# A change to a kernel

A Trainium2 kernel in Tile. Each change is traced through the code before it is run; then its result is given, and at the end why.

## The inputs

From the reference program:

~~~python
D_MODEL = 1024
BATCH = 1
SEQ = 256
DEPTH = 1
ATT_HEADS = 8
ATT_HEAD_DIM = D_MODEL // ATT_HEADS
ATT_WIDTH = ATT_HEADS * ATT_HEAD_DIM
MOBA_BLOCK = 256
MOBA_TOPK = 3
Q_CHUNK = 16
REL_BUCKETS = 32
REL_MAX_DIST = 128
ML_HEADS = 4
ML_HEAD_DIM = D_MODEL // ML_HEADS
ML_WIDTH = ML_HEADS * ML_HEAD_DIM
ML_CHUNK = 64
CONV_WIDTH = 4
EPS = 1e-6
NEG_INF = -1e30
SPLIT = [ATT_WIDTH] * 4 + [ML_WIDTH] * 5 + [ML_HEADS, ML_HEADS] + [D_MODEL, D_MODEL]
D_IN = sum(SPLIT)
SPLIT_IDX = tuple(int(i) for i in np.cumsum(SPLIT)[:-1])
kernel_name = 'moba_mlstm_gated_hybrid'
_drawn_inputs = setup_inputs
def setup_inputs(seed: int = 0) -> dict:
    key = jax.random.key(seed)
    ks = jax.random.split(key, 18)
    f32 = jnp.float32
    def nrm(k, shape, s):
        return jax.random.normal(k, shape, f32) * s
    D = D_MODEL
    return {
        'x': nrm(ks[0], (BATCH, SEQ, D), 1.0),
        'c': nrm(ks[1], (BATCH, D), 1.0),
        'w_ada': nrm(ks[2], (DEPTH, D, 3 * D), 0.5 * D ** -0.5),
        'b_ada': nrm(ks[3], (DEPTH, 3 * D), 0.02),
        'norm_w': 1.0 + nrm(ks[4], (DEPTH, D), 0.02),
        'w_in': nrm(ks[5], (DEPTH, D, D_IN), D ** -0.5),
        'q_norm_w': 1.0 + nrm(ks[6], (DEPTH, ATT_HEAD_DIM), 0.02),
        'k_norm_w': 1.0 + nrm(ks[7], (DEPTH, ATT_HEAD_DIM), 0.02),
        'rel_bias': nrm(ks[8], (REL_BUCKETS, ATT_HEADS), 0.5),
        'conv_w': nrm(ks[9], (DEPTH, CONV_WIDTH, 2 * ML_WIDTH), CONV_WIDTH ** -0.5),
        'conv_b': nrm(ks[10], (DEPTH, 2 * ML_WIDTH), 0.02),
        'b_igate': nrm(ks[11], (DEPTH, ML_HEADS), 0.1),
        'b_fgate': jnp.linspace(3.0, 6.0, ML_HEADS, dtype=f32)[None, :] + nrm(ks[12], (DEPTH, ML_HEADS), 0.1),
        'ml_norm_w': 1.0 + nrm(ks[13], (DEPTH, ML_WIDTH), 0.02),
        'w_att_proj': nrm(ks[14], (DEPTH, ATT_WIDTH, D), ATT_WIDTH ** -0.5),
        'w_ml_proj': nrm(ks[15], (DEPTH, ML_WIDTH, D), ML_WIDTH ** -0.5),
        'w_out': nrm(ks[16], (DEPTH, D, D), D ** -0.5),
    }
def setup_inputs(seed=0):
    import zlib
    import numpy as np
    out = dict(_drawn_inputs(seed))
    spreads = {}
    factors = {'b_ada': 3.751,
     'norm_w': 8.0,
     'q_norm_w': 8.0,
     'k_norm_w': 8.0,
     'rel_bias': 2.821,
     'conv_b': 8.0,
     'b_igate': 8.0,
     'ml_norm_w': 8.0}
    for name, (base, spread) in spreads.items():
        noise = np.random.default_rng([zlib.crc32(name.encode()), seed]).standard_normal(out[name].shape)
        drawn = base * np.exp(spread * noise) if base else spread * noise
        out[name] = __import__('jax').numpy.asarray(drawn.astype(out[name].dtype))
    for name, factor in factors.items():
        out[name] = (out[name] * factor).astype(out[name].dtype)
    return out
~~~

## The kernel

This version passes the check below. Parts that the changes do not touch are left out, as marked.

~~~python
import math
from contextlib import ExitStack
import concourse.bass as bass
import concourse.tile as tile
from concourse import mybir
from concourse._compat import with_exitstack
from concourse.masks import make_identity
F32 = mybir.dt.float32
F32R = mybir.dt.float32r
AF = mybir.ActivationFunctionType
OP = mybir.AluOpType
AX = mybir.AxisListType
D = 1024
S = 256
KT = 8
AH, AD = 8, 128
MH, MD = 4, 256
EPS = 1e-6
NEG = -1e30
BUCKETS = 32
RING, WS_AT = 1152, 80
COL = dict(qa=0, ka=1024, va=2048, za=3072, qm=4096, km=5120, vm=6144, zm=7168, om=8192,
           ig=9216, fg=9220, ga=9224, gm=10248)
D_IN = 11272
P_NW, P_SH, P_SC, P_GT, NPRM = 0, 8, 16, 24, 32
# ... lines 26 to 31 left out
WARM = 1
KX = 248
NR = 1536 + KX + 8
def rel_bucket_starts():
    first, ratio = BUCKETS // 2, math.log(128 / (BUCKETS // 2))
    out = []
    for dist in range(S):
        if dist < first:
            out.append(dist)
        else:
            out.append(min(first + int(math.log(dist / first) / ratio * (BUCKETS - first) + 1e-9),
                           BUCKETS - 1))
    return out
@with_exitstack
def tile_hybrid(ctx: ExitStack, tc: tile.TileContext, x, c, params, params2, rel_t, w_row, ada_mod, ada_gate,
                w_in, w_att_proj, w_ml_proj, w_out, out):
    nc = tc.nc
    PS = bass.MemoryType.PSUM
# ... lines 50 to 55 left out
    consts = ctx.enter_context(tc.tile_pool(name="consts", bufs=1))
    rawp = ctx.enter_context(tc.tile_pool(name="rawp", bufs=6))
    dram = ctx.enter_context(tc.tile_pool(name="dram", bufs=1, space=bass.MemoryType.DRAM))
    ctx.enter_context(tc.manual_schedule())
    ident = consts.tile([128, 128], F32, name="ident")
    ones = consts.tile([128, 128], F32, name="ones")
    prm = consts.tile([128, NPRM], F32, name="prm")
    prm2 = consts.tile([128, NPRM2], F32, name="prm2")
    relT = consts.tile([AH, BUCKETS], F32, name="relT")
    rvec = consts.tile([AH, 384], F32, name="rvec")
    hTh = consts.tile([128, KT, S], F32R, name="hTh")
    hTl = consts.tile([128, KT, S], F32R, name="hTl")
    Ab = consts.tile([128, KT], F32, name="Ab")
    Bb = consts.tile([128, KT], F32, name="Bb")
    b1 = consts.tile([128, KT], F32, name="b1")
    mhalf = consts.tile([128, 16], F32, name="mhalf")
    qns = consts.tile([128, 1], F32, name="qns")
    ssx = consts.tile([128, 2], F32, name="ssx")
    rsx = consts.tile([128, 2], F32, name="rsx")
    rvd = dram.tile([32, AH, 384], F32, name="rvd")
    bgt = prm2[:36, P_G:P_G + 1]
    p1 = ExitStack()
    ph = p1.enter_context(tc.tile_pool(name="ph1", bufs=1, reuse_waits="tile"))
    pp = p1.enter_context(tc.tile_pool(name="ps1", bufs=1, space=PS))
    xt = ph.tile([128, 2, D], F32, name="xt")
    xnT = ph.tile([128, KT, S], F32, name="xnT")
# ... lines 82 to 91 left out
    adat, wrow, wsp, hf = {}, {}, {}, {}
    def load_ada(k):
        t = ph.tile([128, 2, D], F32, name="adat", bufs=4)
        for s in (1, 0):
            nc.sync.dma_start(t[:, s], ada_mod[k, s])
        adat[k] = t
    def load_row(k):
        t = rawp.tile([128, 2048], F32, name="raw")
        for c0, c1 in ((0, 512), (512, NR)) if k < 4 else ((0, NR),):
            nc.sync.dma_start(t[:, c0:c1], w_row[k, :, c0:c1])
        wrow[k] = t
    def modulation(k):
        kc = slice(k, k + 1)
        for s, m, b, r in ((1, prm[:, P_NW + k:P_NW + k + 1], b1[:, kc], Ab), (0, 1.0, prm[:, P_SH + k:P_SH + k + 1], Bb)):
            nc.vector.tensor_tensor_reduce(sq[:, 1], adat[k][:, s], cb, m, b, OP.mult, OP.add, r[:, kc])
    sums = {}
    def modulation_sum(k, s):
        if s:
            sums[k] = ph.tile([128, 2], F32, name="sums", bufs=2)
        nc.vector.tensor_tensor_reduce(sq[:, 1], adat[k][:, s], cb, 1.0, 0.0, OP.mult, OP.add, sums[k][:, s:s + 1])
    def modulation_scale(k):
        kc = slice(k, k + 1)
        nc.scalar.activation(Ab[:, kc], sums[k][:, 1:2], AF.Identity, scale=prm[:, P_NW + k:P_NW + k + 1], bias=b1[:, kc])
    def modulation_shift(k):
        kc = slice(k, k + 1)
        nc.scalar.activation(Bb[:, kc], sums[k][:, 0:1], AF.Identity, bias=prm[:, P_SH + k:P_SH + k + 1])
    def modulate(k, parts="ij"):
        kc = slice(k, k + 1)
        if "i" in parts:
            nc.scalar.activation(hTh[:, k], xnT[:, k], AF.Identity, scale=Ab[:, kc], bias=Bb[:, kc])
        if "j" not in parts:
            return
        hf[k] = ph.tile([128, S], F32, name="hf", bufs=2)
        nc.scalar.activation(hf[k], xnT[:, k], AF.Identity, scale=Ab[:, kc], bias=Bb[:, kc])
    def modulate_low(k):
        nc.vector.tensor_tensor(hTl[:, k], hf[k], hTh[:, k].bitcast(F32), op=OP.subtract)
    def split_hi(k, c0, c1, copy=nc.scalar.copy):
        if k not in wsp:
            wsp[k] = (ph.tile([128, NR], F32R, name="wrh", bufs=3), ph.tile([128, NR], F32R, name="wrl", bufs=3))
        copy(wsp[k][0][:, c0:c1], wrow[k][:, c0:c1])
    def split_low(k, e, c0, c1):
        h, l = wsp[k]
        cs = slice(c0, c1)
        e.tensor_tensor(l[:, cs], wrow[k][:, cs], h[:, cs].bitcast(F32), op=OP.subtract)
    def mm_row(k, ch, passes=(0, 1, 2)):
        h, l = wsp[k]
        n = 512 if ch < 3 else NR - 1536
        cs = slice(ch * 512, ch * 512 + n)
        ops = ((hTh, h), (hTl, h), (hTh, l)) if ch else ((hTh, h), (hTh, l), (hTl, h))
        for i in passes:
            a, b = ops[i]
            for t in range(2):
                nc.tensor.matmul(pm[ch][:, t], a[:, k, t * 128:(t + 1) * 128], b[:, cs],
                                 start=k == 0 and i == 0 and (ch < 3 or t == 0),
                                 stop=k == KT - 1 and i == 2 and (ch < 3 or t == 1), skip_group_check=ch == 3)
    lp = [0]
    def next_loads(n):
        while n and lp[0] < len(P1_LOADS):
            (load_ada if P1_LOADS[lp[0]][0] == "A" else load_row)(int(P1_LOADS[lp[0]][1]))
            lp[0] += 1
            n -= 1
    next_loads(4)
    diag = ph.tile([128, 2, 128], F32, name="diag")
    sq = ph.tile([128, 2, D], F32, name="sq")
    cb = ph.tile([128, D], F32, name="cb")
    pp.tile([128, 512], F32, name="aux1")
    pp.tile([128, 1024], F32, name="pm1")
    pp.tile([128, 512], F32, name="pg")
    pw = pp.tile([128, 2, 512], F32, name="warm", tag="pm0")
    def keep_clock(n):
        for _ in range(n):
            nc.tensor.matmul(pw[:, 0, 0:128], ident, ident, start=True, stop=True)
    keep_clock(WARM)
    pc = [pp.tile([128, 512], F32, name="pc0", tag="pg"), pp.tile([128, D], F32, name="pc1", tag="pm2")]
    for n in range(2):
        nc.tensor.matmul(pc[n][:, 0:512], ones[0:1, :], crow[:, n * 512:(n + 1) * 512], start=True, stop=True)
    def root(t):
        nc.gpsimd.tensor_tensor(rsx[:, t:t + 1], ssx[:, t:t + 1], mhalf[:, 0:1], op=OP.pow)
    nc.vector.tensor_tensor_reduce(sq[:, 0], xt[:, 0], xt[:, 0], 1.0 / D, EPS, OP.mult, OP.add, ssx[:, 0:1])
    root(0)
    nc.scalar.activation(sq[:, 1], xt[:, 1], AF.Square, scale=1.0 / 32, accum_out=ssx[:, 1:2])
    nc.gpsimd.tensor_scalar(ssx[:, 1:2], ssx[:, 1:2], EPS, None, op0=OP.add)
    root(1)
    for n in range(2):
        nc.vector.tensor_copy(cb[:, n * 512:(n + 1) * 512], pc[n][:, 0:512])
    nc.vector.scalar_tensor_tensor(b1, prm[:, P_SC:P_SC + 8], 1.0, prm[:, P_NW:P_NW + 8], op0=OP.add, op1=OP.mult)
    for t in range(2):
        nc.scalar.activation(diag[:, t], ident, AF.Copy, scale=rsx[:, t:t + 1])
    xps = {}
    def x_transposes(kp):
        pa = pp.tile([128, 2, 256], F32, name="xps", tag=("pm1", "aux1", "pg", "aux1")[kp])
        for t in range(2):
            for kk in range(2):
                k = 2 * kp + kk
                o, v = pa[:, kk, t * 128:(t + 1) * 128], xt[:, t, k * 128:(k + 1) * 128]
                nc.tensor.matmul(o, v, diag[:, t], start=t == 0 and kk == 0, stop=t == 1 and kk == 1,
                                 skip_group_check=True)
        xps[kp] = pa
    def x_copy(kp):
        nc.scalar.copy(xnT[:, 2 * kp:2 * kp + 2, :], xps[kp])
    pm = [None, None, None, None]
    def open_banks(last):
        if last:
            pm[3] = pp.tile([128, 2, NR - 1536], F32, name="pg")
        for i in () if last else (0, 1, 2):
            pm[i] = pp.tile([128, 2, 512], F32, name=f"pm{i}", tag=f"pm{i}")
    def some(*what):
        return lambda k: [mm_row(k, ch, (i,)) for ch, i in what]
    def rel_prep(part):
        bk = rel_bucket_starts()
        for b in range(8 * part, 8 * part + 8):
            ds_ = [d for d in range(S) if bk[d] == b]
            m0, m1 = 255 - max(ds_), 255 - min(ds_) + 1
            nc.gpsimd.tensor_copy(rvec[:, m0:m1], relT[:, b:b + 1].to_broadcast([AH, m1 - m0]))
    def late_params():
        nc.sync.dma_start(prm2, params2)
    def q_scale():
        nc.vector.tensor_scalar(qns, prm2[:, P_QN:P_QN + 1], AD ** -0.5, None, op0=OP.mult)
    def rel_write():
        nc.sync.dma_start(rvd.rearrange("b h m -> h b m"), rvec[:, None, :].to_broadcast([AH, 32, 384]))
    for step in P1_STEPS:
        op, k = step[0], int(step[1])
        if op == "L":
            next_loads(k)
        else:
            dict(C=modulation, H=modulate, R=rel_prep, K=keep_clock, T=x_transposes, t=x_copy, B=open_banks,
                 w=lambda k: split_hi(k, 0, 512), x=lambda k: split_hi(k, 512, 1024), y=lambda k: split_hi(k, 1024, NR),
                 U=lambda k: split_low(k, nc.vector, 0, 512), z=lambda k: split_low(k, nc.vector, 512, 1024),
# ... lines 220 to 222 left out
                 P=lambda k: mm_row(k, 0), Q=lambda k: mm_row(k, 1, (0, 1)), q=lambda k: mm_row(k, 1, (2,)),
                 N=lambda k: mm_row(k, 2), M=lambda k: mm_row(k, 3),
                 n=some((2, 0), (2, 1), (3, 0), (3, 1)), m=some((2, 2), (3, 2)),
                 e=some((0, 0), (0, 1), (0, 2), (1, 0), (1, 1), (1, 2), (2, 0), (2, 1), (3, 0), (3, 1), (2, 2), (3, 2))
                 )[op](k)
    chunks = []
    def seg(kind, src, c0, name, stat=None):
        for hf in range(2):
            chunks.append(dict(kind=kind, src=src, c0=c0, half=hf, n=512, name=name, stat=stat))
    chunks.append(dict(kind="tok", src=win, c0=COL["ka"] + KX, half=1, n=512 - KX, name="ka", stat=None))
    seg("tok", win, COL["va"], "va")
    seg("ws", win, COL["za"], "za")
    seg("ws", win, COL["qm"], "qm")
    seg("ws", win, COL["km"], "km")
    seg("ws", watt, 0, "att", "ya")
    seg("tok", win, COL["zm"], "zm")
    seg("tok", win, COL["vm"], "vm")
    seg("tok", win, COL["om"], "om")
    seg("ws", win, COL["ga"], "ga")
    seg("ws", win, COL["gm"], "gm")
    seg("ws", wml, 0, "ml", "ym")
    seg("tok", wout, 0, "out", "y")
    NCH = len(chunks)
    NG = 4 * NCH
    C = {}
    for i, ch in enumerate(chunks):
        C[ch["name"], ch["half"]] = i
    def done(name, half):
        return 4 * (C[name, half] + 1)
    loads = []
    raw_of = {}
    last_use = {}
    def add_load(fn):
        loads.append(fn)
        return len(loads) - 1
    def raw_tile():
        return rawp.tile([128, 2048], F32, name="raw")
    rawt = {}
    def mk_single(c0, n, q):
        def f():
            t = raw_tile()
            v = t.rearrange("p (k n) -> p k n", k=4)
            nc.sync.dma_start(v[:, :, 0:n], win[:, 4 * q:4 * q + 4, c0:c0 + n])
            return v
        return f
    def mk_pair(src, c0, kp):
        def f():
            t = raw_tile()
            v = t.rearrange("p (k n) -> p k n", k=2)
            nc.sync.dma_start(v, src[:, 2 * kp:2 * kp + 2, c0:c0 + 1024])
            return v
        return f
    NSINGLE = 3
    GSEG = ("att", "zm", "vm", "om")
    gate_loads = []
    for i, ch in enumerate(chunks):
        if i < NSINGLE:
            for q in range(2):
                li = add_load(mk_single(ch["c0"] + 512 * ch["half"], ch["n"], q))
                for g in (2 * q, 2 * q + 1):
                    raw_of[4 * i + g] = (li, slice(2 * (g % 2), 2 * (g % 2) + 2), slice(0, ch["n"]))
                last_use[li] = 4 * i + 2 * q + 1
        elif ch["half"] == 0:
            if ch["name"] in GSEG:
                gate_loads.append(add_load(mk_pair(ada_gate, 0, len(gate_loads))))
            for kp in range(4):
                li = add_load(mk_pair(ch["src"], ch["c0"], kp))
                for hf in range(2):
                    raw_of[4 * (i + hf) + kp] = (li, slice(0, 2), slice(hf * 512, hf * 512 + 512))
                last_use[li] = 4 * (i + 1) + kp
    xload = add_load(lambda: None)
    issued = [0]
    def issue(n):
        while issued[0] < min(n, len(loads) - 1):
            rawt[issued[0]] = loads[issued[0]]()
            issued[0] += 1
    issue(2)
# ... lines 300 to 304 left out
    hl = ctx.enter_context(tc.tile_pool(name="hl", bufs=1, reuse_waits="tile"))
    ps = ctx.enter_context(tc.tile_pool(name="ps", bufs=1, space=PS, reuse_waits="tile"))
    SL = {}
    FREE = {'s2': 112, 's1': 96, 's4': 48}
    def free(tag):
        if tag in FREE:
            hl.tile([128, FREE.pop(tag)], F32, name="free_" + tag, bufs=1)
    def slot(tag, shape, dt, name):
        free(tag)
        return hl.tile(shape, dt, name=name, tag=tag, bufs=1)
    def aux(shape):
        return ps.tile(shape, F32, name="aux", bufs=4)
    whl = {}
    HB = 5
    pool_lo = set()
    for nm in ("qm", "km"):
        for hf in range(2):
            pool_lo.update((done(nm, hf) + 3, done(nm, hf) + 4))
    def split(g, between=()):
        li, ks, cs = raw_of[g]
        w = rawt[li][:, ks, cs]
        n = chunks[g // 4]["n"]
        at0 = WS_AT if chunks[g // 4]["kind"] == "ws" else 0
        h = hl.tile([128, RING], F32R, name="wh", bufs=HB)[:, at0:at0 + 1024].rearrange("p (k n) -> p k n", k=2)[:, :, 0:n]
        l = hl.tile([128, RING], F32R, name="wl", bufs=HB)[:, at0:at0 + 1024].rearrange("p (k n) -> p k n", k=2)[:, :, 0:n]
        nc.scalar.copy(h, w)
        for fn, a in between:
            fn(*a)
        e = nc.gpsimd if g in pool_lo else nc.vector
        e.tensor_tensor(l, w, h.bitcast(F32), op=OP.subtract)
        whl[g] = (h, l)
    hooks, hooks_between = {}, {}
    def at(step, fn, *a):
        hooks.setdefault(step, []).append((fn, a))
    def between(step, fn, *a):
        hooks_between.setdefault(step, []).append((fn, a))
    T = {}
    def qk_evac(ps_t, which, half, c0=0, n=512):
        if which + "t" not in T:
            T[which + "t"] = slot("s0" if which == "q" else "s1", [128, 2, 2, 512], F32, which + "t")
            T[which + "T"] = slot("s2" if which == "q" else "s3", [128, AH, S], F32, which + "T")
        nc.scalar.copy(T[which + "t"][:, half, :, c0:c0 + n], ps_t[:, :, 0:n])
    def qk_ms(which, half):
        sqt = hl.tile([128, 2, 512], F32, name="sqt", tag="scr", bufs=2)
        nc.scalar.activation(sqt, T[which + "t"][:, half], AF.Square)
        ms = hl.tile([128, 8], F32, name="ms", bufs=4)
        nc.vector.tensor_reduce(ms, sqt.rearrange("p t (h d) -> p (t h) d", d=AD), axis=AX.X, op=OP.add)
        nc.gpsimd.tensor_scalar(ms, ms, 1.0 / AD, EPS, op0=OP.mult, op1=OP.add)
        nc.gpsimd.tensor_tensor(ms, ms, mhalf[:, 0:8], op=OP.pow)
        T["ms", which, half] = ms
    def qk_norm(which, half):
        v = T[which + "t"][:, half].rearrange("p t (h d) -> p (t h) d", d=AD)
        nc.vector.tensor_tensor(v, v, T["ms", which, half].unsqueeze(2).to_broadcast([128, 8, AD]), op=OP.mult)
    def qk_T(which, half):
        tok, dst = T[which + "t"], T[which + "T"]
        sc = qns if which == "q" else prm2[:, P_KN:P_KN + 1]
        for h0 in (4 * half, 4 * half + 2):
            pa = aux([128, 2, 256])
            for hh in range(2):
                for t in range(2):
                    nc.tensor.transpose(pa[:, hh, t * 128:(t + 1) * 128],
                                        tok[:, half, t, (h0 % 4 + hh) * 128:(h0 % 4 + hh + 1) * 128], ident)
            nc.scalar.activation(dst[:, h0:h0 + 2, :], pa, AF.Copy, scale=sc)
    def bias_read():
        L = 384
        Tb = slot("bias", [128, AH, S], F32, "Tb")
        for a in range(4):
            src = bass.AP(tensor=rvd.tensor, offset=rvd.offset + 127 - 32 * a,
                          ap=[[AH * L - 1, 32], [L, AH], [1, S]])
            nc.sync.dma_start(Tb[32 * a:32 * a + 32], src)
        T["Tb"] = Tb
    f = slice(32, 36)
    def gates_evac():
        gt = hl.tile([128, 2, 2, 32], F32, name="gt")
        nc.gpsimd.memset(gt, 0.0)
        nc.scalar.copy(gt[:, :, :, 0:4], pm[3][:, :, KX:KX + 8].rearrange("p t (g h) -> p t g h", g=2))
        T["gt"] = gt.rearrange("p t g h -> p t (g h)")
    def gates_0():
        G = slot("s6", [36, 8, S], F32, "G")
        T["G"] = G
        pa = aux([36, S])
        for t in range(2):
            nc.tensor.transpose(pa[:, t * 128:(t + 1) * 128], T["gt"][:, t, 0:36], ident)
        nc.scalar.activation(G[f, 0], pa[f], AF.Identity, bias=bgt[f])
        nc.scalar.activation(G[0:4, 0], pa[0:4], AF.Identity, bias=bgt[0:4])
    def gates_1():
        G = T["G"]
        nc.scalar.activation(G[f, 1], G[f, 0], AF.Abs)
        nc.scalar.activation(G[f, 1], G[f, 1], AF.Exp, scale=-1.0)
        nc.gpsimd.memset(G[0:4, 2], 0.0)
        nc.gpsimd.tensor_scalar(G[f, 2], G[f, 1], 1.0, None, op0=OP.add)
        nc.gpsimd.tensor_scalar(G[f, 4], G[f, 2], -1.0, None, op0=OP.add)
        nc.gpsimd.tensor_tensor(G[f, 4], G[f, 4], G[f, 1], op=OP.subtract)
        nc.gpsimd.tensor_scalar(G[f, 5], G[f, 0], 0.0, None, op0=OP.min)
    def gates_2():
        G = T["G"]
        nc.scalar.activation(G[f, 3], G[f, 2], AF.Ln)
    def gates_3():
        G = T["G"]
        nc.vector.reciprocal(G[f, 2], G[f, 2])
        nc.gpsimd.tensor_tensor(G[f, 4], G[f, 4], G[f, 2], op=OP.mult)
        nc.gpsimd.tensor_tensor(G[f, 3], G[f, 3], G[f, 4], op=OP.subtract)
        nc.gpsimd.tensor_tensor(G[f, 5], G[f, 5], G[f, 3], op=OP.subtract)
    def gates_copy():
        G = T["G"]
        nc.scalar.copy(G[0:4, 1], G[f, 5])
    def gates_4():
        G = T["G"]
        nc.vector.tensor_tensor_scan(G[0:4, 3], G[0:4, 1], G[0:4, 2], 0.0, op0=OP.add, op1=OP.add)
        GE = hl.tile([36, S], F32, name="GE")
        T["GE"] = GE
        nc.gpsimd.memset(GE, 0.0)
        nc.vector.tensor_tensor(GE[0:4], G[0:4, 0], G[0:4, 3], op=OP.subtract)
        nc.vector.tensor_tensor_scan(G[0:4, 4], GE[0:4], GE[0:4], 0.0, op0=OP.max, op1=OP.max)
    def gates_5():
        G = T["G"]
        nc.vector.tensor_scalar(G[0:4, 5], G[0:4, 4], -1.0, None, op0=OP.mult)
        nc.vector.tensor_tensor(G[0:4, 6], G[0:4, 3], G[0:4, 4], op=OP.add)
        nc.scalar.activation(T["GE"][32:36], G[0:4, 6], AF.Exp, scale=-1.0)
        T["md"] = dram.tile([4, S], F32, name="md")
        nc.sync.dma_start(T["md"], G[0:4, 5])
    def gates_6():
        NM = hl.tile([128, MH, 384], F32, name="NM")
        T["NM"] = NM
        md = T["md"]
        nc.sync.dma_start(NM[:, :, 0:S], bass.AP(tensor=md.tensor, offset=md.offset,
                                                 ap=[[0, 128], [S, MH], [1, S]]))
    def gates_7():
        NM = T["NM"]
        nc.gpsimd.tensor_copy(NM[:, :, 256:384], NM[:, :, 128:256])
        for c0 in (0, 256):
            nc.gpsimd.affine_select(NM[:, :, c0:c0 + 128], NM[:, :, c0:c0 + 128], pattern=[[0, MH], [1, 128]],
                                    compare_op=OP.is_ge, fill=NEG, base=0, channel_multiplier=-1)
    def gates_T():
        pa = aux([128, 2, 64])
        for t in range(2):
            nc.tensor.transpose(pa[:, t, 0:36], T["GE"][:, t * 128:(t + 1) * 128], ident[:36, :36])
        gc = hl.tile([128, 2, 36], F32, name="gc")
        nc.vector.tensor_copy(gc, pa[:, :, 0:36])
        T["gc"] = gc
    def gates_D():
        DT = T["NM"]
        for h in range(MH):
            nc.scalar.activation(DT[:, h, 0:256], DT[:, h, 0:256], AF.Exp, bias=T["gc"][:, 0, h:h + 1])
            nc.scalar.activation(DT[:, h, 256:384], DT[:, h, 256:384], AF.Exp, bias=T["gc"][:, 1, h:h + 1])
    def att_qk(h):
# ... lines 451 to 456 left out
        P = hl.tile([128, 384], F32, name="P", bufs=3)
        st = hl.tile([128, 4], F32, name="st", bufs=3)
# ... lines 459 to 463 left out
    def att_exp(h):
        P, st = T["P", h]
        nc.scalar.activation(P[:, 0:256], P[:, 0:256], AF.Exp, scale=-1.0, bias=st[:, 0:1], accum_out=st[:, 2:3])
        nc.scalar.activation(P[:, 256:384], P[:, 256:384], AF.Exp, scale=-1.0, bias=st[:, 1:2],
                             accum_out=st[:, 3:4])
    def att_norm(h):
        P, st = T["P", h]
        nc.vector.reciprocal(st[:, 2:4], st[:, 2:4])
        nc.vector.tensor_scalar(P[:, 0:256], P[:, 0:256], st[:, 2:3], None, op0=OP.mult)
        nc.vector.tensor_scalar(P[:, 256:384], P[:, 256:384], st[:, 3:4], None, op0=OP.mult)
    def att_PT(h):
        P = T["P", h][0]
        pa = aux([128, 384])
        nc.tensor.transpose(pa[:, 0:128], P[:, 256:384], ident)
        nc.tensor.transpose(pa[:, 128:256], P[:, 0:128], ident)
        nc.tensor.transpose(pa[:, 256:384], P[:, 128:256], ident)
        nc.scalar.copy(T["PT"][:, h], pa)
    def att_av(h0):
# ... lines 482 to 485 left out
        pa = aux([128, 2, 256])
# ... lines 487 to 492 left out
        yf = hl.tile([128, 2, 256], F32, name="yf", tag="scr", bufs=2)
        hs = slice(h0, h0 + 2)
# ... lines 495 to 497 left out
    def ev_va(pt, half):
        if half == 0:
            T["va"] = slot("s4", [128, 2, D], F32, "vat")
        nc.scalar.copy(T["va"][:, :, half * 512:half * 512 + 512], pt)
    def ev_za(pt, half):
        if half == 0:
            T["za"] = slot("s0", [128, AH, S], F32, "zat")
        nc.scalar.activation(T["za"][:, 4 * half:4 * half + 4], pt, AF.Silu)
    def conv(pt, half, nm, q):
        if nm not in T:
            T[nm] = slot("s3" if nm == "qm" else "s0", [128, KT, S], F32, nm + "T")
        base = (0 if nm == "qm" else 8) + 4 * half
        ii = (2 * q, 2 * q + 1)
        def col(r):
            return prm2[:, r:r + 1]
# ... lines 513 to 515 left out
        for j in (2, 1, 0):
            sh = 3 - j
            for i in ii:
                d = T[nm][:, 4 * half + i, sh:]
                nc.vector.scalar_tensor_tensor(d, pt[:, i, :S - sh], col(P_CW + 16 * j + base + i), d,
                                               op0=OP.mult, op1=OP.add)
    def conv_silu(half, nm, q):
        d = T[nm][:, 4 * half + 2 * q:4 * half + 2 * q + 2]
        nc.scalar.activation(d, d, AF.Silu)
    def ev_att(pt, half):
        if half == 0:
            T["att"] = slot("s4", [128, KT, S], F32, "attT")
        nc.scalar.copy(T["att"][:, 4 * half:4 * half + 4], pt)
    def ev_zm(pt, half):
        if half == 0:
            T["zm"] = slot("s1", [128, 2, D], F32, "zmt")
        nc.scalar.activation(T["zm"][:, :, half * 512:half * 512 + 512], pt, AF.Silu)
    def ev_vm(pt, half):
        if half == 0:
            T["vm"] = slot("s0", [128, 2, MH, MD + 2], F32R, "vaug")
            T["vml"] = slot("s6", [128, 2, MH, MD], F32R, "vml")
            nc.gpsimd.tensor_copy(T["vm"][:, :, :, MD:MD + 2],
                                  ones[:, 0:16].rearrange("p (t h n) -> p t h n", t=2, h=MH))
        v, hs = pt.rearrange("p t (h d) -> p t h d", d=MD), slice(2 * half, 2 * half + 2)
        nc.scalar.copy(T["vm"][:, :, hs, 0:MD], v)
        nc.vector.tensor_tensor(T["vml"][:, :, hs], v, T["vm"][:, :, hs, 0:MD].bitcast(F32), op=OP.subtract)
    def ev_om(pt, half):
        if half == 0:
            T["om"] = slot("s2", [128, 2, D], F32, "omt")
        nc.scalar.activation(T["om"][:, :, half * 512:half * 512 + 512], pt, AF.Sigmoid)
    def ev_ga(pt, half):
        if half == 0:
            T["ga"] = slot("s5", [128, KT, S], F32, "gat")
        v = T["ga"][:, 4 * half:4 * half + 4]
        nc.scalar.activation(v, pt, AF.Sigmoid)
        nc.gpsimd.tensor_tensor(v, v, T["att"][:, 4 * half:4 * half + 4], op=OP.mult)
    def ev_gm(pt, half):
        if half == 0:
            T["gm"] = slot("s1", [128, KT, S], F32, "gmt")
        nc.scalar.activation(T["gm"][:, 4 * half:4 * half + 4], pt, AF.Sigmoid)
    def ev_ml(pt, half):
        if half == 0:
            T["yh"], T["yl"] = hTh, hTl
        for q in range(2):
            ks = slice(4 * half + 2 * q, 4 * half + 2 * q + 2)
            yf = hl.tile([128, 2, 256], F32, name="yf", tag="scr", bufs=2)
            nc.vector.tensor_tensor(yf, pt[:, 2 * q:2 * q + 2], T["gm"][:, ks], op=OP.mult)
            nc.vector.tensor_tensor(yf, yf, T["ga"][:, ks], op=OP.add)
            nc.scalar.copy(T["yh"][:, ks], yf)
            nc.vector.tensor_tensor(T["yl"][:, ks], yf, T["yh"][:, ks].bitcast(F32), op=OP.subtract)
    def ml_scores(h):
        qm, km = T["qm"], T["km"]
        pa = aux([128, 384])
# ... lines 569 to 575 left out
        if "SDh" not in T:
            SD = slot("s5", [128, 2, MH, 384], F32R, "SD")
# ... lines 578 to 580 left out
    def ml_num(h):
        SDh, SDl, vm, vml, so = T["SDh"], T["SDl"], T["vm"], T["vml"], T["om"]
        if "den" not in T:
            T["den"] = hl.tile([128, 2, MH], F32, name="den")
            T["ssq"] = hl.tile([128, 2, MH], F32, name="ssq")
        for t in range(2):
# ... lines 587 to 595 left out
            sqm = hl.tile([128, MD], F32, name="sqm", bufs=2)
            nc.scalar.activation(sqm, u, AF.Square, accum_out=T["ssq"][:, t, h:h + 1])
    def ml_y(hp):
        hs = slice(2 * hp, 2 * hp + 2)
        so, sz = T["om"], T["zm"]
        em = T["gc"][:, :, 32 + 2 * hp:34 + 2 * hp]
        r = hl.tile([128, 2, 2], F32, name="r", bufs=2)
        f = hl.tile([128, 2, 2], F32, name="f", bufs=2)
# ... lines 604 to 610 left out
        for t in range(2):
            for hh in range(2):
                h = 2 * hp + hh
                u = so[:, t, h * MD:(h + 1) * MD]
                nc.vector.scalar_tensor_tensor(u, u, f[:, t, hh:hh + 1], sz[:, t, h * MD:(h + 1) * MD],
                                               op0=OP.mult, op1=OP.mult)
    def ml_T(kp):
        if kp == 0:
            T["ymh"] = slot("s0", [128, KT, S], F32R, "ymh")
            T["yml"] = slot("s3", [128, KT, S], F32R, "yml")
        pa = aux([128, 2, 256])
        for kk in range(2):
            for t in range(2):
                k = 2 * kp + kk
                nc.tensor.transpose(pa[:, kk, t * 128:(t + 1) * 128], T["om"][:, t, k * 128:(k + 1) * 128], ident)
        for kk in range(2):
            k = 2 * kp + kk
            wcol = prm2[:, P_ML + k:P_ML + k + 1]
            nc.scalar.activation(T["ymh"][:, k], pa[:, kk], AF.Copy, scale=wcol)
            nc.vector.scalar_tensor_tensor(T["yml"][:, k], pa[:, kk], wcol, T["ymh"][:, k].bitcast(F32),
                                           op0=OP.mult, op1=OP.subtract)
    def gate_init():
        T["cb"] = slot("bias", [128, D], F32, "cbg")
        T["gcol"] = hl.tile([128, KT], F32, name="gcol")
        nc.scalar.dma_start(T["cb"], bass.AP(tensor=c.tensor, offset=c.offset, ap=[[0, 128], [1, D]]))
    def gate_acc(j):
        w = rawt[gate_loads[j // 2]][:, j % 2]
        nc.vector.tensor_tensor_reduce(w, w, T["cb"], 1.0, prm[:, P_GT + j:P_GT + j + 1], OP.mult, OP.add,
                                       T["gcol"][:, j:j + 1])
    def gate_write():
        T["gd"] = dram.tile([KT, 128], F32, name="gd")
        nc.sync.dma_start(T["gd"].rearrange("k p -> p k"), T["gcol"])
    def gate_read():
        gd = T["gd"]
        T["gateb"] = slot("s4", [128, D], F32, "gateb")
        nc.sync.dma_start(T["gateb"], bass.AP(tensor=gd.tensor, offset=gd.offset, ap=[[0, 128], [1, D]]))
    def load_x():
        t = raw_tile()
        T["x"] = t.rearrange("p (t d) -> p t d", t=2)
        nc.sync.dma_start(T["x"], x2)
    def ev_out(pt, c0, n, t):
        cs = slice(c0, c0 + n)
        o = hl.tile([128, n], F32, name="o", tag="scr", bufs=2)
        nc.vector.tensor_tensor(o, pt, T["gateb"][:, cs], op=OP.mult)
        nc.vector.tensor_tensor(o, o, T["x"][:, t, cs], op=OP.add)
        nc.sync.dma_start(o2[:, t, cs], o)
    EV = dict(va=ev_va, za=ev_za, att=ev_att,
              zm=ev_zm, vm=ev_vm, om=ev_om, ga=ev_ga, gm=ev_gm, ml=ev_ml)
    at(0, q_scale)
    at(0, qk_evac, pm[2], "k", 0)
# ... lines 661 to 679 left out
    for step, fn in ((5, gates_1), (8, gates_2), (10, gates_3), (12, gates_copy), (13, gates_4), (15, gates_5),
                     (17, gates_6), (17, gates_T), (18, gates_7), (21, gates_D)):
        at(step, fn)
    for nm in ("qm", "km"):
        for hf in range(2):
            s = done(nm, hf)
            for q in range(2):
                at(s + q, lambda i, *a: conv(mmt[i], *a), C[nm, hf], hf, nm, q)
                at(s + q + 1, conv_silu, hf, nm, q)
    for q in range(2):
        at(done("za", 0) + 1 + q, att_av, 2 * q)
        at(done("za", 1) + 1 + q, att_av, 4 + 2 * q)
    s = done("km", 0)
    at(s + 3, ml_scores, 0)
    at(s + 4, ml_scores, 1)
    s = done("km", 1)
    at(s + 3, ml_scores, 2)
    at(s + 4, ml_scores, 3)
    at(4 * C["att", 0] - 10, gate_init)
    gate_left = {}
    for q, nm in enumerate(GSEG):
        s = 4 * C[nm, 0] - 4
        at(s, gate_acc, 2 * q)
        at(s + 1, gate_acc, 2 * q + 1)
        gate_left[s + 1] = gate_loads[q]
    at(4 * C["ga", 0], gate_write)
    at(4 * C["gm", 0] + 4, gate_read)
    for hp in range(2):
        s = done("om", hp)
        at(s + 1, ml_num, 2 * hp)
        at(s + 2, ml_num, 2 * hp + 1)
        at(s + 3, ml_y, hp)
        at(s + 7, ml_T, 2 * hp)
        at(s + 8, ml_T, 2 * hp + 1)
    A = HB - 1
    cons = {}
    for li, g in last_use.items():
        cons.setdefault(g, []).append(li)
    consumed = set()
    mmt = {}
    def pump():
        n = 0
        while n in consumed:
            n += 1
        issue(n + 6)
    ps.tile([128, 512], F32, name="aux", bufs=4)
    early = {1: [(qk_evac, (pm[0], "q", 0))], 3: [(qk_evac, (pm[1], "q", 1)), (qk_ms, ("q", 0))]}
    stat = dict(ya=("yah", "yal"), ym=("ymh", "yml"), y=("yh", "yl"))
    for g in range(A):
        split(g)
        for fn, a in early.get(g, []):
            fn(*a)
        consumed.update(li for li in cons.get(g, []) if li not in gate_loads)
    pump()
    for g in range(NG):
        ci, kp = divmod(g, 4)
        ch = chunks[ci]
        if g + A < NG:
            split(g + A, hooks_between.get(g, []))
            consumed.update(li for li in cons.get(g + A, []) if li not in gate_loads)
        if kp == 0:
            if ci > 0:
                pc = chunks[ci - 1]
                if pc["name"] == "ka":
                    qk_evac(mmt[ci - 1], "k", 1, KX, 512 - KX)
                    qk_ms("k", 1)
                elif pc["name"] in EV:
                    EV[pc["name"]](mmt[ci - 1], pc["half"])
                elif pc["name"] == "out":
                    for t in range(2):
                        ev_out(mmt[ci - 1][:, t], pc["half"] * 512, 512, t)
            sh = [128, 2, 512] if ch["kind"] == "tok" else [128, 4, 256]
            if ci < NCH - 1:
                mmt[ci] = ps.tile(sh, F32, name="mm", bufs=2)
        for fn, a in hooks.get(g, []):
            fn(*a)
        if g in gate_left:
            consumed.add(gate_left[g])
        pump()
        if g == NG - 8:
            load_x()
        sh_, sl_ = (hTh, hTl) if ch["stat"] is None else (T[stat[ch["stat"]][0]], T[stat[ch["stat"]][1]])
        wh, wl = whl[g]
        if ci == NCH - 1:
            continue
        for kk in range(2):
            k = 2 * kp + kk
            first, last = k == 0, k == KT - 1
            if ch["kind"] == "tok":
                for t in range(2):
                    a, b = sh_[:, k, t * 128:(t + 1) * 128], sl_[:, k, t * 128:(t + 1) * 128]
                    o = mmt[ci][:, t, 0:ch["n"]]
                    nc.tensor.matmul(o, a, wh[:, kk], start=first, stop=False)
                    nc.tensor.matmul(o, a, wl[:, kk], start=False, stop=False)
                    nc.tensor.matmul(o, b, wh[:, kk], start=False, stop=last)
            else:
                for i in range(4):
                    cs = slice(i * 128, (i + 1) * 128)
                    o = mmt[ci][:, i]
                    nc.tensor.matmul(o, wh[:, kk, cs], sh_[:, k], start=first and i % 2 == 0, stop=False,
                                     skip_group_check=True)
                    nc.tensor.matmul(o, wh[:, kk, cs], sl_[:, k], start=False, stop=False, skip_group_check=True)
                    nc.tensor.matmul(o, wl[:, kk, cs], sh_[:, k], start=False, stop=last and i % 2 == 1,
                                     skip_group_check=True)
    ci = NCH - 1
    for t, c0, n in ((0, 0, 512), (1, 0, 256), (1, 256, 256)):
        pt = ps.tile([128, n], F32, name="mm", bufs=2)
        for k in range(KT):
            wh, wl = whl[4 * ci + k // 2]
            wh, wl = wh[:, k % 2, c0:c0 + n], wl[:, k % 2, c0:c0 + n]
            a, b = T["yh"][:, k, t * 128:(t + 1) * 128], T["yl"][:, k, t * 128:(t + 1) * 128]
            nc.tensor.matmul(pt, a, wh, start=k == 0, stop=False)
            nc.tensor.matmul(pt, a, wl, start=False, stop=False)
            nc.tensor.matmul(pt, b, wh, start=False, stop=k == KT - 1)
        ev_out(pt, 512 + c0, n, t)
_OUTS = [((1, 256, 1024), 'float32')]
def _lay_out(x, c, w_ada, b_ada, norm_w, w_in, q_norm_w, k_norm_w, rel_bias, conv_w, conv_b, b_igate, b_fgate,
             ml_norm_w, w_att_proj, w_ml_proj, w_out):
    import numpy as np
    params = np.zeros((128, NPRM), x.dtype)
    params2 = np.zeros((128, NPRM2), x.dtype)
    for p, col, a in ((params, P_NW, norm_w), (params, P_SH, b_ada), (params2, P_CB, conv_b),
                      (params2, P_ML, ml_norm_w), (params2, P_QN, q_norm_w), (params2, P_KN, k_norm_w),
                      (params2, P_CW, conv_w)):
        a = a.reshape(-1, 128).T
        p[:, col:col + a.shape[1]] = a
    params2[0:4, P_G] = b_igate[0]
    params2[32:36, P_G] = b_fgate[0]
    w_row = np.concatenate([w_in[0, :, :1536 + KX], w_in[0, :, COL["ig"]:COL["ig"] + 8]], axis=1).reshape(KT, 128, NR)
    ada_mod = w_ada[0, :, :2 * D].reshape(D, 2, KT, 128).transpose(2, 1, 3, 0)
    ada_gate = w_ada[0, :, 2 * D:].reshape(D, KT, 128).transpose(2, 1, 0)
    return dict(x=x, c=c.reshape(1, D), params=params, params2=params2, rel_t=rel_bias.T, w_row=w_row, ada_mod=ada_mod, ada_gate=ada_gate,
                w_in=w_in, w_att_proj=w_att_proj, w_ml_proj=w_ml_proj, w_out=w_out)
def kernel(**inputs):
    import numpy as _np
    import concourse.bacc as _bacc
    import concourse.tile as _tile
    from concourse import mybir as _mybir
    from concourse.bass_utils import run_bass_kernel_spmd as _run
    nc = _bacc.Bacc("TRN2", target_bir_lowering=False, num_devices=1)
    arrays, args = {}, []
    for name, a in _lay_out(**{k: _np.asarray(v) for k, v in inputs.items()}).items():
        a = _np.ascontiguousarray(a)
        arrays[f"in_{name}_dram"] = a
        args.append(nc.dram_tensor(f"in_{name}_dram", a.shape, _mybir.dt.from_np(a.dtype), kind="ExternalInput").ap())
    for i, (shape, dtype) in enumerate(_OUTS):
        dt = _mybir.dt.from_np(_np.dtype(dtype))
        args.append(nc.dram_tensor(f"out_{i}_dram", shape, dt, kind="ExternalOutput").ap())
    with _tile.TileContext(nc) as tc:
        tile_hybrid(tc, *args)
    r = _run(nc, [arrays], core_ids=[0])
    return r.results[0]["out_0_dram"]
~~~

## The check

Each version is built for the chip and then run in the instruction-level simulator with its race detector on. The run must end, and the outputs must be finite and agree with the reference within bounds. A version can fail by a data race, a semaphore race, a deadlock, NaN or inf, wrong values, a read of memory that it has not written, or a refusal by the build. The simulator fills memory that was never written with NaN and refuses most reads of bytes that still belong to an earlier tile. Tile gives a tile its slot at its first write; tiles of one tag take their slots in the order in which the code first writes them, while other ready work may be reordered; a deadlock over slots is found when the kernel is built.

## Change 1, to the kernel above

~~~diff
--- before.py
+++ after.py
@@ -226,7 +226,11 @@
                  e=some((0, 0), (0, 1), (0, 2), (1, 0), (1, 1), (1, 2), (2, 0), (2, 1), (3, 0), (3, 1), (2, 2), (3, 2))
                  )[op](k)
     chunks = []
+    STRASSEN = ('zm',)
     def seg(kind, src, c0, name, stat=None):
+        if name in STRASSEN:
+            chunks.append(dict(kind="str", src=src, c0=c0, half=0, n=512, name=name, stat=stat))
+            return
         for hf in range(2):
             chunks.append(dict(kind=kind, src=src, c0=c0, half=hf, n=512, name=name, stat=stat))
     chunks.append(dict(kind="tok", src=win, c0=COL["ka"] + KX, half=1, n=512 - KX, name="ka", stat=None))
@@ -243,12 +247,18 @@
     seg("ws", wml, 0, "ml", "ym")
     seg("tok", wout, 0, "out", "y")
     NCH = len(chunks)
-    NG = 4 * NCH
-    C = {}
+    C, step0, owner = {}, [], []
     for i, ch in enumerate(chunks):
         C[ch["name"], ch["half"]] = i
+        step0.append(len(owner))
+        owner.extend([i] * (14 if ch["kind"] == "str" else 4))
+    NG = len(owner)
+    for nm in STRASSEN:
+        C[nm, 1] = C[nm, 0]
+    def start(name, half=0):
+        return step0[C[name, half]]
     def done(name, half):
-        return 4 * (C[name, half] + 1)
+        return step0[C[name, half]] + (14 if name in STRASSEN else 4)
     loads = []
     raw_of = {}
     last_use = {}
@@ -272,24 +282,35 @@
             nc.sync.dma_start(v, src[:, 2 * kp:2 * kp + 2, c0:c0 + 1024])
             return v
         return f
+    def mk_quarter(src, c0, r, h):
+        def f():
+            v = raw_tile().rearrange("p (k n) -> p k n", k=4)
+            nc.sync.dma_start(v, src[:, 4 * r:4 * r + 4, c0 + 512 * h:c0 + 512 * h + 512])
+            return v
+        return f
     NSINGLE = 3
-    GSEG = ("att", "zm", "vm", "om")
+    GSEG = ("gm", "gm", "ml", "ml")
     gate_loads = []
+    blocks = {}
     for i, ch in enumerate(chunks):
         if i < NSINGLE:
             for q in range(2):
                 li = add_load(mk_single(ch["c0"] + 512 * ch["half"], ch["n"], q))
                 for g in (2 * q, 2 * q + 1):
-                    raw_of[4 * i + g] = (li, slice(2 * (g % 2), 2 * (g % 2) + 2), slice(0, ch["n"]))
-                last_use[li] = 4 * i + 2 * q + 1
+                    raw_of[step0[i] + g] = (li, slice(2 * (g % 2), 2 * (g % 2) + 2), slice(0, ch["n"]))
+                last_use[li] = step0[i] + 2 * q + 1
+        elif ch["kind"] == "str":
+            for r, h, last in ((0, 0, 7), (0, 1, 3), (1, 1, 13), (1, 0, 11)):
+                blocks[ch["name"], r, h] = li = add_load(mk_quarter(ch["src"], ch["c0"], r, h))
+                last_use[li] = step0[i] + last
         elif ch["half"] == 0:
-            if ch["name"] in GSEG:
+            for _ in range(GSEG.count(ch["name"])):
                 gate_loads.append(add_load(mk_pair(ada_gate, 0, len(gate_loads))))
             for kp in range(4):
                 li = add_load(mk_pair(ch["src"], ch["c0"], kp))
                 for hf in range(2):
-                    raw_of[4 * (i + hf) + kp] = (li, slice(0, 2), slice(hf * 512, hf * 512 + 512))
-                last_use[li] = 4 * (i + 1) + kp
+                    raw_of[step0[i + hf] + kp] = (li, slice(0, 2), slice(hf * 512, hf * 512 + 512))
+                last_use[li] = step0[i + 1] + kp
     xload = add_load(lambda: None)
     issued = [0]
     def issue(n):
@@ -321,10 +342,15 @@
         for hf in range(2):
             pool_lo.update((done(nm, hf) + 3, done(nm, hf) + 4))
     def split(g, between=()):
-        li, ks, cs = raw_of[g]
-        w = rawt[li][:, ks, cs]
-        n = chunks[g // 4]["n"]
-        at0 = WS_AT if chunks[g // 4]["kind"] == "ws" else 0
+        ch = chunks[owner[g]]
+        if ch["kind"] == "str":
+            j = g - step0[owner[g]]
+            w = form(ch["name"], j // 2)[:, 2 * (j % 2):2 * (j % 2) + 2]
+        else:
+            li, ks, cs = raw_of[g]
+            w = rawt[li][:, ks, cs]
+        n = ch["n"]
+        at0 = WS_AT if ch["kind"] == "ws" else 0
         h = hl.tile([128, RING], F32R, name="wh", bufs=HB)[:, at0:at0 + 1024].rearrange("p (k n) -> p k n", k=2)[:, :, 0:n]
         l = hl.tile([128, RING], F32R, name="wl", bufs=HB)[:, at0:at0 + 1024].rearrange("p (k n) -> p k n", k=2)[:, :, 0:n]
         nc.scalar.copy(h, w)
@@ -339,6 +365,83 @@
     def between(step, fn, *a):
         hooks_between.setdefault(step, []).append((fn, a))
     T = {}
+    def block(name, r, h):
+        return rawt[blocks[name, r, h]]
+    def form(name, p):
+        if p == 4:
+            return T["t1", name]
+        return block(name, *((0, 0), (0, 1), (1, 0), (0, 0), None, (1, 0), (1, 1))[p])
+    def sum_forms(name, which, u):
+        us = slice(2 * u, 2 * u + 2)
+        if which == 1 and u == 0:
+            T["t1", name] = slot("bias", [128, 4, 512], F32, "t1")
+        o, a, b = {1: (None, (0, 0), (0, 1)), 3: ((0, 1), (0, 1), (1, 1)), 2: ((0, 0), None, (1, 1)),
+                   4: ((1, 0), (0, 0), (1, 0))}[which]
+        o, a, b = ((T["t1", name] if i is None else block(name, *i))[:, us] for i in (o, a, b))
+        nc.gpsimd.tensor_tensor(o, a, b, op=OP.add)
+    def left_sums():
+        Sh = hl.tile([128, 64 + 4 * 512], F32R, name="Sh")[:, 64:].rearrange("p (s k m) -> p s k m", s=4, k=4)
+        Sl = hl.tile([128, 4 * 512], F32R, name="Sl").rearrange("p (s k m) -> p s k m", s=4, k=4)
+        r = slot("bias", [128, 4, 4, 128], F32, "lsum")
+        q = [(slice(4 * (i % 2), 4 * (i % 2) + 4), slice(128 * (i // 2), 128 * (i // 2) + 128)) for i in range(4)]
+        for i in range(4):
+            nc.gpsimd.tensor_tensor(r[:, i], hTh[:, q[i][0], q[i][1]].bitcast(F32), hTl[:, q[i][0], q[i][1]].bitcast(F32),
+                                    op=OP.add)
+        nc.gpsimd.tensor_tensor(r[:, 3], r[:, 2], r[:, 3], op=OP.subtract)
+        nc.gpsimd.tensor_tensor(r[:, 2], r[:, 0], r[:, 2], op=OP.subtract)
+        nc.gpsimd.tensor_tensor(r[:, 0], r[:, 3], r[:, 0], op=OP.subtract)
+        nc.gpsimd.tensor_tensor(r[:, 1], r[:, 1], r[:, 0], op=OP.add)
+        T["Sh"], T["Sl"], T["lsum"] = Sh, Sl, r
+    def left_split(i):
+        nc.scalar.copy(T["Sh"][:, i], T["lsum"][:, i])
+        nc.gpsimd.tensor_tensor(T["Sl"][:, i], T["lsum"][:, i], T["Sh"][:, i].bitcast(F32), op=OP.subtract)
+    def left(p, k):
+        i = (None, 2, None, 0, 3, None, 1)[p]
+        if i is not None:
+            return T["Sh"][:, i, k], T["Sl"][:, i, k]
+        k, t = ((k, 0), None, (4 + k, 0), None, None, (4 + k, 1))[p]
+        return hTh[:, k, t * 128:(t + 1) * 128], hTl[:, k, t * 128:(t + 1) * 128]
+    def str_evac(ci, p):
+        ch, (ba, bb) = chunks[ci], mmt[ci]
+        put = PIECE[ch["name"]]
+        if p == 0:
+            T["pa"] = hl.tile([128, 2, 512], F32, name="pa", tag="scr", bufs=2)
+            nc.scalar.copy(T["pa"][:, 0], ba[:, 0])
+        elif p == 1:
+            nc.vector.tensor_tensor(T["pa"][:, 1], ba[:, 1], T["pa"][:, 0], op=OP.add)
+        elif p == 2:
+            put(ba[:, 0], 0, 0)
+        elif p == 3:
+            T["pu"] = hl.tile([128, 2, 512], F32, name="pu", tag="scr", bufs=2)
+            for i in (1, 0):
+                nc.vector.tensor_tensor(T["pu"][:, i], bb[:, 1], T["pa"][:, i], op=OP.add)
+        elif p == 4:
+            nc.vector.tensor_tensor(T["pu"][:, 1], bb[:, 0], T["pu"][:, 1], op=OP.subtract)
+            put(T["pu"][:, 1], 1, 1)
+        elif p == 5:
+            nc.vector.tensor_tensor(T["pa"][:, 0], ba[:, 1], T["pu"][:, 0], op=OP.add)
+            put(T["pa"][:, 0], 1, 0)
+        else:
+            nc.vector.tensor_tensor(T["pu"][:, 0], bb[:, 0], T["pu"][:, 0], op=OP.subtract)
+            put(T["pu"][:, 0], 0, 1)
+    def put_zm(v, t, h):
+        if "zm" not in T:
+            T["zm"] = slot("s1", [128, 2, D], F32, "zmt")
+        nc.scalar.activation(T["zm"][:, t, h * 512:h * 512 + 512], v, AF.Silu)
+    def put_om(v, t, h):
+        if "om" not in T:
+            T["om"] = slot("s2", [128, 2, D], F32, "omt")
+        nc.scalar.activation(T["om"][:, t, h * 512:h * 512 + 512], v, AF.Sigmoid)
+    def put_vm(v, t, h):
+        if "vm" not in T:
+            T["vm"] = slot("s0", [128, 2, MH, MD + 2], F32R, "vaug")
+            T["vml"] = slot("s6", [128, 2, MH, MD], F32R, "vml")
+            nc.gpsimd.tensor_copy(T["vm"][:, :, :, MD:MD + 2],
+                                  ones[:, 0:16].rearrange("p (t h n) -> p t h n", t=2, h=MH))
+        v, hs = v.rearrange("p (h d) -> p h d", d=MD), slice(2 * h, 2 * h + 2)
+        nc.scalar.copy(T["vm"][:, t, hs, 0:MD], v)
+        nc.vector.tensor_tensor(T["vml"][:, t, hs], v, T["vm"][:, t, hs, 0:MD].bitcast(F32), op=OP.subtract)
+    PIECE = dict(zm=put_zm, om=put_om, vm=put_vm)
     def qk_evac(ps_t, which, half, c0=0, n=512):
         if which + "t" not in T:
             T[which + "t"] = slot("s0" if which == "q" else "s1", [128, 2, 2, 512], F32, which + "t")
@@ -695,17 +798,24 @@
     s = done("km", 1)
     at(s + 3, ml_scores, 2)
     at(s + 4, ml_scores, 3)
-    at(4 * C["att", 0] - 10, gate_init)
+    at(start("ga"), gate_init)
     gate_left = {}
     for q, nm in enumerate(GSEG):
-        s = 4 * C[nm, 0] - 4
+        s = start(nm) - 4 + 2 * (q % 2)
         at(s, gate_acc, 2 * q)
         at(s + 1, gate_acc, 2 * q + 1)
         gate_left[s + 1] = gate_loads[q]
-    at(4 * C["ga", 0], gate_write)
-    at(4 * C["gm", 0] + 4, gate_read)
+    at(start("ml"), gate_write)
+    at(start("ml") + 2, gate_read)
+    at(start("qm"), left_sums)
+    for i, j in enumerate((2, 0, 3, 1)):
+        at(start("qm") + 1 + i, left_split, j)
+    for nm in STRASSEN:
+        s = start(nm)
+        for w, u, g in ((1, 0, -7), (1, 1, -6), (3, 0, -5), (3, 1, -5), (2, 0, -4), (2, 1, -3), (4, 0, 0), (4, 1, 1)):
+            at(s + g, sum_forms, nm, w, u)
     for hp in range(2):
-        s = done("om", hp)
+        s = done("om", hp) + (4 * hp if "om" in STRASSEN else 0)
         at(s + 1, ml_num, 2 * hp)
         at(s + 2, ml_num, 2 * hp + 1)
         at(s + 3, ml_y, hp)
@@ -732,8 +842,11 @@
         consumed.update(li for li in cons.get(g, []) if li not in gate_loads)
     pump()
     for g in range(NG):
-        ci, kp = divmod(g, 4)
+        ci = owner[g]
+        kp = g - step0[ci]
         ch = chunks[ci]
+        if ch["kind"] == "str" and kp and kp % 2 == 0:
+            str_evac(ci, kp // 2 - 1)
         if g + A < NG:
             split(g + A, hooks_between.get(g, []))
             consumed.update(li for li in cons.get(g + A, []) if li not in gate_loads)
@@ -743,13 +856,17 @@
                 if pc["name"] == "ka":
                     qk_evac(mmt[ci - 1], "k", 1, KX, 512 - KX)
                     qk_ms("k", 1)
+                elif pc["kind"] == "str":
+                    str_evac(ci - 1, 6)
                 elif pc["name"] in EV:
                     EV[pc["name"]](mmt[ci - 1], pc["half"])
                 elif pc["name"] == "out":
                     for t in range(2):
                         ev_out(mmt[ci - 1][:, t], pc["half"] * 512, 512, t)
-            sh = [128, 2, 512] if ch["kind"] == "tok" else [128, 4, 256]
-            if ci < NCH - 1:
+            sh = [128, 4, 256] if ch["kind"] == "ws" else [128, 2, 512]
+            if ch["kind"] == "str":
+                mmt[ci] = [ps.tile(sh, F32, name="mm", bufs=2) for _ in range(2)]
+            elif ci < NCH - 1:
                 mmt[ci] = ps.tile(sh, F32, name="mm", bufs=2)
         for fn, a in hooks.get(g, []):
             fn(*a)
@@ -761,6 +878,16 @@
         sh_, sl_ = (hTh, hTl) if ch["stat"] is None else (T[stat[ch["stat"]][0]], T[stat[ch["stat"]][1]])
         wh, wl = whl[g]
         if ci == NCH - 1:
+            continue
+        if ch["kind"] == "str":
+            p, ba, bb = kp // 2, *mmt[ci]
+            o = (ba[:, 0], ba[:, 1], ba[:, 0], bb[:, 1], bb[:, 0], ba[:, 1], bb[:, 0])[p]
+            for kk in range(2):
+                k = 2 * (kp % 2) + kk
+                a, b = left(p, k)
+                nc.tensor.matmul(o, a, wh[:, kk], start=k == 0 and p in (0, 1, 3, 4), stop=False, skip_group_check=True)
+                nc.tensor.matmul(o, a, wl[:, kk], start=False, stop=False, skip_group_check=True)
+                nc.tensor.matmul(o, b, wh[:, kk], start=False, stop=k == 3, skip_group_check=True)
             continue
         for kk in range(2):
             k = 2 * kp + kk
@@ -785,7 +912,7 @@
     for t, c0, n in ((0, 0, 512), (1, 0, 256), (1, 256, 256)):
         pt = ps.tile([128, n], F32, name="mm", bufs=2)
         for k in range(KT):
-            wh, wl = whl[4 * ci + k // 2]
+            wh, wl = whl[step0[ci] + k // 2]
             wh, wl = wh[:, k % 2, c0:c0 + n], wl[:, k % 2, c0:c0 + n]
             a, b = T["yh"][:, k, t * 128:(t + 1) * 128], T["yl"][:, k, t * 128:(t + 1) * 128]
             nc.tensor.matmul(pt, a, wh, start=k == 0, stop=False)
@@ -816,7 +943,7 @@
     import concourse.tile as _tile
     from concourse import mybir as _mybir
     from concourse.bass_utils import run_bass_kernel_spmd as _run
-    nc = _bacc.Bacc("TRN2", target_bir_lowering=False, num_devices=1)
+    nc = _bacc.Bacc("TRN2", target_bir_lowering=False, num_devices=1, dynamic_dma_scratch_size=2048)
     arrays, args = {}, []
     for name, a in _lay_out(**{k: _np.asarray(v) for k, v in inputs.items()}).items():
         a = _np.ascontiguousarray(a)
~~~

### Trace

1. Hunks in order.
 - `seg`: one "str" chunk for zm.
 - `step0`/`owner`/`start`/`done`: step indices; zm gets 14 steps.
 - `mk_quarter`, `blocks`, `GSEG`: tag raw (6 slots, 8 KiB each), gate loads moved to gm and ml.
 - `split`: source through `form`.
 - `sum_forms`, `left_sums`, `left_split`, `str_evac`, `put_*`: new tiles Sh and Sl, tag bias (t1, lsum), tag scr (pa, pu), slot s1.
 - Hooks: gate timing, sums, om offset.
 - Main loop: evacuation calls, two mm tiles for zm (four PSUM banks), seven product groups.
 - Last chunk: `whl[step0[ci] + ...]`.
 - Bacc: DMA scratch 2048.

2. Step numbers. Chunks are ka 0, va 1-2, za 3-4, qm 5-6, km 7-8, att 9-10, zm 11, vm 12-13, om 14-15, ga 16-17, gm 18-19, ml 20-21, out 22-23. `step0` is 4i up to zm=44, then vm 58/62, om 66/70, ga 74/78, gm 82/86, ml 90/94, out 98/102; NG=106. Numbers below 44 are unchanged, so hooks for earlier chunks keep their places. `C["zm", 1]` is an alias, and `done("om", hp)` gives 70 and 74.

3. Raw loads. za 6-9, qm 10-13, km 14-17, att 18-21, zm 22 (0,0), 23 (0,1), 24 (1,1), 25 (1,0), vm 26-29, om 30-33, ga 34-37, gates 38-39, gm 40-43, gates 44-45, ml 46-49, out 50-53.
 - Are 22 and 23 in `rawt` at hook 37? At g=36 `split(40)` consumes 18, so n=19 and `issue(25)` covers up to 24. They are, and 24 too, before hook 39. Load 25 comes at g=37.
 - During zm: at g=43 n=22 and issue reaches 27. At g=47 `split(51)` consumes 22 (last 7), n=24, issue reaches 29. Loads 28 and 29 reuse the slots of 22 and 23; the last readers of 22 are sum 4 (g=44, 45) and split(51), and that of 23 is split(47), all earlier in the code. At g=53 `split(57)` consumes 24, n=26, issue reaches 31. vm0 splits start at g=54 and have 26-29; om0's split(66) at g=62 has load 30.
 - Gates: ga is consumed by split(78..81) at g=74..77, so n=38 and issue reaches 43. `gate_acc` at 78..81 has 38 and 39, and split(82) at g=78 has 40. At g=82 n=41, issue reaches 46, which split(90) at g=86 needs. Loads 44 and 45 are read at 86..89. At g=90 n=47, issue reaches 52; split(98) at g=94 has 50. `load_x` at g=98 follows all loads and reuses slot 48, consumed at g=92. No starvation.

4. In-place right-hand sums. Could a sum overwrite a block before its raw value is split?
 - p0 needs raw (0,0): split(44) at g=40 reads rows 0:2 and hook 40 then writes `sum_forms(2, u=0)` there; split(45) and u=1 pair at g=41. Splits precede hooks within a step.
 - p1 uses (0,1) after sum 3 at g=39, while sum 1 read raw (0,1) at 37 and 38.
 - p2 needs raw (1,0): split(48), split(49) at 44, 45, each ahead of sum 4 on the same rows.
 - p3 reads t2 at 46, 47; p4 reads t1 at 48, 49; p5 reads t4 at 50, 51; p6 reads raw (1,1) at 52, 53.
 The half index `j % 2` equals `u` in each case, and `last` values 7, 3, 13, 11 match the final reads.

5. Algebra, as every right-hand sum is an add. t1=b11+b12, t3=b12+b22, t2=b11+b12+b22, t4=t2+b21. `left_sums`, followed in place: r3=A21-A22, r2=A11-A21, r0=A21-A22-A11, r1=A12+A21-A22-A11. `left` picks 2, 0, 3, 1 for p=1, 3, 4, 6, and A11, A12, A22 for p=0, 2, 5.
 - C11: ba0 = p0+p2 = A11b11+A12b21. Correct.
 - C22 = p4-(p3+p1+p0). p4-p3 = A11b11+A11b12-(A21-A22-A11)b22; less p1 gives A11b11+A21b12+A22b22; less p0 gives A21b12+A22b22. Correct.
 - C21 = (p1+p5)+(p3+p0), with ba1 accumulating p5 on p1. p3+p1+p0 = A21b11-A22(b11+b12+b22); adding p5 gives A21b11+A22b21. Correct.
 - C12 = (p4+p6)-(p3+p0) = A11b12+A12b22. Correct.
 The `put` targets (0,0), (1,1), (1,0), (0,1) as (token half, column half) match.

6. PSUM. Each [128,512] F32 half is one 2 KiB bank. Starts fall at k==0 of p=0, 1, 3, 4 on ba0, ba1, bb1, bb0, one per bank; p2, p5, p6 have no start and must add. Per the Trainium skill on PSUM, a matmul without `first_mm` accumulates where the bits are set, and neither `last_mm` nor ScalarE/VectorE reads clear them. No other start touches those banks between. Does an evacuation miss its value? p0 is copied at kp=2, before p2 writes ba0 at kp=4; p1 is read at kp=4, before p5 at kp=10; p4 at kp=10, before p6 at kp=12. Same-tile tracking makes the writer wait. Reads concurrent with matmuls are on another bank.

7. The mm tag with two slots. At g=44 `ev_att` reads mmt[10] before ba and bb are created. ba is first written at g=44, bb at g=50, in creation order. mmt[12] is made at g=58 after `str_evac(11, 6)`, so ba and bb both have all readers traced. No slot cycle.

8. Tag scr: pa at g=46 and pu at g=52 take two slots of 4 KiB, the size sqt already has. The next printed scr tile is in `ev_ml` at g=94. Slot s1: zm is first written at g=50, after att's matmuls ended at 43; `ml_y` reads zm at 73 and 77, and gm takes s1 at g=86.

9. Tag bias: Tb, lsum (g=20), t1 (g=37), cbg (g=74). lsum's last reader is `left_split` at 24, t1's is split(53) at g=49. Would Tb still be read after 20? `att_qk` and its hook steps are left out. `att_av(6)` runs at 22 and needs exp, norm and PT of head 7 first, which suggests but does not prove that the last Tb read precedes; hooks registered for step 20 in the left-out lines run before `left_sums`. This remains an unseen risk.

10. New operands. GpSimd touches only SBUF tiles in the sums. `Sh` is written as F32R by a scalar copy and `Sl` by a subtract into F32R, as wh and wl are. Only `Sh[:, 64:]` is viewed; all four indices are written at 21..24, and first used at p1 (g=46). VectorE adds have one PSUM input, one SBUF. Shapes: lsum[:, i] is [128,4,128], equal to the hTh quarter.

11. Gates. cb is loaded at 74, `gate_acc` covers j=0..7 at 78..81 and 86..89, `gate_write` at 90 follows all, and `gate_read` at 92 puts gateb in s4 after att's last reader at g=82. First use is `ev_out` at 102.

12. Space in bytes. Slots s0..s6, bias with free tiles: 8256+8576+8640+8192+8384+12288+8192+8192=70720. wh+wl 46080, scr 8192. Smaller hl tiles (NM 6144, P 4608, sqm 2048, GE 1024, gt 512, gc 288, rest about 350) about 15000. consts about 19900, rawp 49152. Old total about 209000 against about 212800 with 16 KiB scratch. New: +8448 (Sh) +8192 (Sl) gives about 225700 against 229376-2048, about 227300. It fits by about 1.6 KB, provided that the left-out lines add no further hl tile. No printed DMA is issued from GpSimd, so the small descriptor scratch has no visible user.

13. Weighing. Loads, in-place sums, algebra, flags and slots all close. The residual risks are the Tb lifetime against `left_sums` at 20 and the narrow space margin. The riskiest new access is the overwrite of (0,0) by sum 2 beside p0's split; it closes on `split(g + A, ...)` standing ahead of `for fn, a in hooks.get(g, [])`. The forecast is a pass.

Verdict before the run: it passes the check (chance of passing: 83 in 100).

### Result

The version passed the check.

## Why change 1 passed

A near version deadlocked:

~~~text
DeadlockException: Deadlock detected!
Tile t1_1972 (needed by I-1973, InstTensorTensor from kernel.py::381) is waiting for a slot of tag 'bias' of pool 'hl' (bufs=1); all of that tag's slots are held by lsum_1922.
Tile raw_2244 (needed by I-2245, InstDMACopy from kernel.py::282) is waiting for a slot of tag 'raw' (without tag= or offset=, a tile's tag is its name) of pool 'rawp' (bufs=6); all of that tag's slots are held by raw_1702, raw_1732, raw_1931, raw_1974, raw_2008, raw_2050.
If the tiles on a line above must be live at the same time, raise bufs= for their tag or give some of them another tag.
  line 955, in kernel: with _tile.TileContext(nc) as tc:
~~~

From that version to this one:

~~~diff
--- before.py
+++ after.py
@@ -808,7 +808,7 @@
     at(start("ml"), gate_write)
     at(start("ml") + 2, gate_read)
-    at(start("att"), left_sums)
+    at(start("qm"), left_sums)
     for i, j in enumerate((2, 0, 3, 1)):
-        at(start("att") + 1 + i, left_split, j)
+        at(start("qm") + 1 + i, left_split, j)
     for nm in STRASSEN:
         s = start(nm)
~~~

The tag `bias` has one slot, and `lsum` must be completely read before `t1` is first written.

In this version `at(start("qm"), left_sums)` writes `lsum` at step 20, and the `left_split` hooks read it at 21 to 24. `sum_forms` first writes `t1` at step 44-7=37. All reads of `lsum` therefore stand before `t1` in the code.

The near version used `start("att")`, which is 36. `lsum` was written at 36 and read by `left_split` at 37, 38, 39 and 40, while `t1` was due at 37. Three of the splits stood behind the write that waited for their tile's release, under `tc.manual_schedule()`. The message names exactly that: `t1_1972` waits for the slot held by `lsum_1922`. The `raw` line, with all six slots held, is likely a consequence, since the stalled sums read and write raw blocks.

The rule comes from the message together with the statement that a slot is taken at a tile's first write. The build stopped, so no program reached a chip.

The trace in hindsight. The forecast was right. Step 9 decided it: `lsum` at 20, its last reader at 24, `t1` at 37.

Step 9 left the last read of `Tb` open because `att_qk` and its hooks are left out; the pass settles it. Step 12 rested on an estimate with about 1.6 KB to spare and on unseen tiles; the build settles that it fits. Step 13 called the in-place sum riskiest, whereas the near run broke at the `bias` slot that step 9 had closed.

To carry over. When several tiles share a tag with `bufs=1` and hooks are moved, list each tile's first write and last read in step numbers, and check that every read of one precedes the first write of the next in code order.
